# A change to a kernel

A Trainium2 kernel in Tile for eight cores. Each change is traced through the code before it is run; then its result is given, and at the end why.

## The inputs

From the reference program:

~~~python
D_MODEL = 1024
BATCH = 1
SEQ = 256
DEPTH = 2
N_MIXERS = 2
ALPHA = (2 * DEPTH) ** 0.25
BETA = (8 * DEPTH) ** -0.25
LN_EPS = 1e-5
D_FF = 2816
GM_WIDTH = 3 * D_MODEL
GM_CHUNK = 128
GM_GROUPS = 16
GM_GCH = GM_WIDTH // GM_GROUPS
HEAD_DIM = 64
N_HEADS = D_MODEL // HEAD_DIM
N_KV = 4
HPG = N_HEADS // N_KV
CMP_BLOCK = 32
CMP_STRIDE = 16
CMP_HIDDEN = 256
SLC_BLOCK = 64
SLC_TOP = 16
WINDOW = 512
Q_BLOCK = 128
ROPE_THETA = 10000.0
NEG = -1e30
NSA_COLS = N_HEADS * HEAD_DIM + 6 * N_KV * HEAD_DIM + 3 * N_HEADS
kernel_name = 'hybrid_gmlp_nsa_macaron_deepnorm'
_first_inputs = setup_float32
_narrow_inputs = setup_float32
_drawn_inputs = setup_float32
def setup_float32(seed: int = 0) -> dict:
    key = jax.random.key(0)
    kx, k0, k1 = jax.random.split(key, 3)
    out = {'x': jax.random.normal(kx, (BATCH, SEQ, D_MODEL), jnp.float32)}
    out.update(_layer(k0, 'l0_', 0))
    out.update(_layer(k1, 'l1_', 1))
    return out
def setup_float32(seed=0):
    import zlib
    import numpy as np
    out = dict(_first_inputs(seed))
    spreads = {}
    factors = {'l0_ln1_g': 5.372,
     'l0_ln1_b': 5.1,
     'l0_gm_ln_g': 8.0,
     'l0_gm_ln_b': 8.0,
     'l0_ln2_g': 5.856,
     'l0_ln2_b': 5.371,
     'l0_ln3_g': 5.567,
     'l0_ln3_b': 5.403,
     'l1_ln1_g': 5.599,
     'l1_ln1_b': 5.219,
     'l1_nsa_cmp_pe_k': 8.0,
     'l1_nsa_cmp_w1_k': 2.751,
     'l1_nsa_cmp_pe_v': 19.074,
     'l1_ln2_g': 28.674,
     'l1_ln2_b': 27.176,
     'l1_ln3_g': 31.964,
     'l1_ln3_b': 30.361}
    for name, (base, spread) in spreads.items():
        noise = np.random.default_rng([zlib.crc32(name.encode()), seed]).standard_normal(out[name].shape)
        drawn = base * np.exp(spread * noise) if base else spread * noise
        out[name] = __import__('jax').numpy.asarray(drawn.astype(out[name].dtype))
    for name, factor in factors.items():
        out[name] = (out[name] * factor).astype(out[name].dtype)
    return out
def setup_float32(seed=0):
    out = dict(_narrow_inputs(seed))
    wider = {'l1_ln2_g': 4.68, 'l1_ln2_b': 4.68, 'l1_ln3_g': 6.34, 'l1_ln3_b': 6.35}
    for name, times in wider.items():
        mean = out[name].mean()
        out[name] = (mean + times * (out[name] - mean)).astype(out[name].dtype)
    return out
def setup_float32(seed=0):
    import zlib
    import numpy as np
    out = dict(_drawn_inputs(seed))
    spreads = {}
    factors = {}
    for name, (base, spread) in spreads.items():
        noise = np.random.default_rng([zlib.crc32(name.encode()), seed]).standard_normal(out[name].shape)
        drawn = base * np.exp(spread * noise) if base else spread * noise
        out[name] = __import__('jax').numpy.asarray(drawn.astype(out[name].dtype))
    for name, factor in factors.items():
        out[name] = (out[name] * factor).astype(out[name].dtype)
    return out
def setup_inputs():
    return {k: jnp.asarray(v).astype(jnp.bfloat16) for k, v in setup_float32(0).items()}
~~~

## The kernel

This version passes the check below.

~~~python
import math
import ml_dtypes
import numpy as np
import concourse.bass as bass
from concourse import mybir
BF = mybir.dt.bfloat16
FH = mybir.dt.float16
F32 = mybir.dt.float32
ACT = mybir.ActivationFunctionType
ALU = mybir.AluOpType
AX = mybir.AxisListType
ENG = mybir.EngineType
GROUPS = [list(range(8))]
ALPHA = 4.0 ** 0.25
EPS = 1e-5
NSUB = 6
GMW = 3072
CORES = ("core_a", "core_b", "hbm")
def input_shard_spec():
    spec = {}
    for l in (0, 1):
        for f in (1, 2):
            spec[f"l{l}_ffn{f}_w_out"] = (CORES, None)
    spec["l0_gm_ln_g"] = (CORES,)
    spec["l0_gm_ln_b"] = (CORES,)
    spec["l0_gm_w_s"] = (CORES, None, None)
    spec["l0_gm_b_s"] = (CORES, None)
    spec["l0_gm_w_out"] = (CORES, None)
    spec["l1_nsa_w_out"] = (CORES, None)
    return spec
def _consts():
    p = np.arange(128)
    n = np.arange(16)
    eye = np.eye(128, dtype=np.float32)
    causal = np.where(p[None, :] <= p[:, None], 0.0, -1e30).astype(np.float32)
    tril = (p[None, :] <= p[:, None]).astype(np.float32)
    cm = []
    for x in (0, 1):
        ok = ((16 * n + 31)[None, :] <= (128 * x + p)[:, None]) & (n < 15)[None, :]
        cm.append(np.where(ok, 0.0, -1e30).astype(np.float32))
    ce = np.concatenate([eye, 0.5 * eye, 0.25 * eye], axis=1)
    cb = np.concatenate([causal, causal.T, cm[0], cm[1]], axis=1)
    ct = np.zeros((128, 256 + 512 + 32), np.float32)
    ct[0:16, 0:128], ct[0:16, 128:256] = cm[0].T, cm[1].T
    for q in range(4):
        ct[q, 256 + 128 * q:384 + 128 * q] = 1.0
    for q in range(2):
        ct[4 + q, 768 + 16 * q:784 + 16 * q] = 1.0
    bm = ((p[:, None] % 16) == (p[None, :] % 16)).astype(np.float32) / 8.0
    cs = np.concatenate([bm, np.full((128, 1), -0.5)], axis=1)
    ep = np.zeros((3, 130), np.float32)
    ep[:, 0:128] = 1.0
    left = np.float32(EPS)
    for q in range(3):
        hi = np.float32(ml_dtypes.bfloat16(left))
        ep[q, 129] = hi
        left = np.float32(left - hi)
    freq = (10000.0 ** (-np.arange(32, dtype=np.float32) / np.float32(32))).astype(np.float32)
    cols = []
    for x in (0, 1):
        ang = (128 * x + p).astype(np.float32)[:, None] * freq[None, :]
        c, s = np.cos(ang), np.sin(ang)
        cols += [c, c, -s, s]
    angc = (16 * n + 31).astype(np.float32)[None, :] * freq[p % 32][:, None]
    cols += [np.cos(angc), np.sin(angc)]
    cols.append((p >= 31).astype(np.float32)[:, None])
    cf = np.concatenate(cols, axis=1).astype(np.float32)
    bf = ml_dtypes.bfloat16
    return dict(ce=ce.astype(bf), cb=cb.astype(bf), ct=ct.astype(bf), ep=ep.astype(bf), tr=tril.astype(bf),
                cs=cs.astype(np.float32), cf=cf)
ONCE = {"ra", "rb", "hx", "hq", "gsq", "gz", "wgt", "rr", "k1", "k2"}
ONCE |= {t + x for x in "01" for t in ("part", "gv", "gu", "rt", "qT", "sig", "nm", "nmr", "pT", "pTc", "oT")}
NSA_ORDER = "LALALALAAAhLAAAAAAAABABBBBABAhBAAABgBABBBAA" + "MBBBBLMBBMgBBMBMhNBhBBMCCC" + "CCCNCCCNCCNCCN"
NEED = {0: 0, 1: 3, 2: 11, 3: 17, 4: 26, 5: 35}
PACE = {("R", 0, 0): 4.2, ("G", 0, 0): 1.4, ("R", 0, 1): 2.8, ("S", 1, 0): 3.9, ("G", 0, 1): 1.4, ("R", 1, 0): 1.6, ("S", 1, 1): 4.5,
        ("R", 1, 1): 3.9, ("R", 2, 0): 4.6, ("R", 2, 1): 4.9, ("R", 3, 0): 4.8, ("R", 3, 1): 1.0, ("G", 3, 1): 9}
FFN_AT = {-1: 1, 3: 1, 6: 1, 10: 1, 12: 1}
AT = {0: {0: 1, 1: 1, 4: 1, 8: 1, 10: 1}, 1: {-1: 1, 1: 1, 4: 1, 5: 1, 7: 1, 8: 1}, 2: FFN_AT, 3: FFN_AT, 5: {-1: 1, 13: 1}, (2, 0): {-1: 1, 5: 1, 8: 1, 10: 1, 12: 1}}
class Kern:
    def __init__(self, tc, ins, outs):
        self.tc, self.nc, self.ins, self.out = tc, tc.nc, ins, outs[0]
    def mm(self, out, lhsT, rhs, start, stop):
        return self.nc.tensor.matmul(out, lhsT, rhs, start=start, stop=stop)
    def ps(self, shape, dt=F32, tag="mm"):
        return self.psum[tag].tile(shape, dt, name=tag, tag=tag)
    def wk(self, shape, dt, tag):
        pool = self.work1 if tag in ONCE else self.work
        return pool.tile(shape, dt, name=tag, tag=tag)
    def load(self, out, in_):
        d = self.nc.sync.dma_start(out=out, in_=in_)
        if self.gate is not None:
            info = mybir.DependencyInfo(mybir.DependencyClass.Sync, mybir.DependencyReason.DATA)
            self.tc.add_manual_dep(d.ins, self.gate.ins.name, info, reason="paced load")
    def release(self, budget, gate, upto=0):
        self.gate = gate
        while self.loads and (budget >= self.loads[0][0] - 0.5 or self.nload - len(self.loads) < upto):
            cost, go = self.loads.pop(0)
            go()
            budget -= cost
        self.gate = None
    def ffn_chunks(self, l, f):
        ins, pid = self.ins, self.pid
        src = ins[f"l{l}_ffn{f}_w_in"].rearrange("(a p) f -> p a f", p=128)
        s2 = ins[f"l{l}_ffn{f}_w_out"]
        def win(a, q):
            def go():
                if (a, q) == (0, 0):
                    self.w[f"ffn{l}{f}"] = (self.fw.tile([128, 8, 2, 352], BF, name="wi", tag="wi"),
                                            self.fw.tile([128, 3, 1024], BF, name="wo", tag="wo"))
                wi = self.w[f"ffn{l}{f}"][0]
                self.load(wi[:, a:a + 4, q, :], src[:, a:a + 4, bass.ds(pid * 352 + 2816 * q, 352)])
            return go
        def wo01():
            self.load(self.w[f"ffn{l}{f}"][1][:, 0:2, :], s2[0:256, :].rearrange("(a p) f -> p a f", p=128))
        def wo2():
            self.load(self.w[f"ffn{l}{f}"][1][0:96, 2, :], s2[256:352, :])
        return [(1.1, win(0, 0)), (1.1, win(0, 1)), (1.1, win(4, 0)), (1.1, win(4, 1)), (1.6, wo01), (0.6, wo2)]
    def gm_chunks(self):
        ins, pp, pid = self.ins, self.pers, self.pid
        wv = pp.tile([128, 8, 384], BF, name="gwv")
        wu = pp.tile([128, 8, 384], BF, name="gwu")
        wgo = pp.tile([96, 4, 1024], BF, name="gwo")
        ws = pp.tile([128, 2, 128], BF, name="gws")
        gG = pp.tile([128, 384], BF, name="gG")
        gB = pp.tile([128, 384], BF, name="gB")
        bsr = pp.tile([128, 2, 128], BF, name="bsr")
        self.nc.gpsimd.memset(bsr[:], 0.0)
        src = ins["l0_gm_w_in"].rearrange("(a p) f -> p a f", p=128)
        self.w["gm"] = (wv, wu, wgo, ws, gG, gB, bsr)
        self.small_gm = [
            lambda: (self.load(self.kt["tr"][:], self.kd["tr"][:, :]),
                     self.load(bsr[0:1, :, :], ins["l0_gm_b_s"][:, :].unsqueeze(0))),
            lambda: (self.load(ws[:], ins["l0_gm_w_s"].rearrange("g t s -> t g s")),
                     self.load(gG[:], ins["l0_gm_ln_g"][:].partition_broadcast(128))),
            lambda: None,
            lambda: None,
            lambda: self.load(gB[:], ins["l0_gm_ln_b"][:].partition_broadcast(128))]
        def win(w, a, off):
            return lambda: self.load(w[:, a:a + 4, :], src[:, a:a + 4, bass.ds(pid * 384 + off, 384)])
        return [(1.2, win(wv, 0, 3072)), (1.2, win(wv, 4, 3072)), (1.2, win(wu, 0, 0)), (1.2, win(wu, 4, 0)), (2.4, lambda: self.load(wgo[:], ins["l0_gm_w_out"].rearrange("(a p) f -> p a f", p=96)))]
    def nsa_chunks(self):
        ins, pp, pid = self.ins, self.pers, self.pid
        wn = pp.tile([128, 8, 648], BF, name="wn")
        src = ins["l1_nsa_w_in"].rearrange("(a p) f -> p a f", p=128)
        grp = pid // 2
        w1 = pp.tile([128, 2, 16, 256], BF, name="w1")
        w2 = pp.tile([128, 2, 2, 64], BF, name="w2")
        pe = pp.tile([16, 2, 128], BF, name="pe")
        wno = pp.tile([128, 1024], BF, name="wno")
        self.w["nsa"] = (wn, w1, w2, pe, wno)
        def q():
            self.load(wn[:, :, 0:128], src[:, :, bass.ds(pid * 128, 128)])
            self.load(wn[:, :, 384:390], src[:, :, bass.ds(pid * 6 + 2560, 6)])
        def kv(j, c0):
            return lambda: self.load(wn[:, :, c0:c0 + 64], src[:, :, bass.ds(grp * 64 + 1024 + 256 * j, 64)])
        self.small_nsa = []
        for k, c in enumerate("kv"):
            self.small_nsa += [
                lambda k=k, c=c: self.load(pe[:, k, :], ins[f"l1_nsa_cmp_pe_{c}"].rearrange("(j l) d -> j (l d)", l=2)),
                lambda k=k, c=c: self.load(w2[:, k], ins[f"l1_nsa_cmp_w2_{c}"].rearrange("(b p) d -> p b d", p=128))]
        for c in ("cb", "ct", "cf"):
            self.small_nsa.append(lambda c=c: self.load(self.kt[c][:], self.kd[c][:, :]))
        def cw(k, h):
            s1 = ins[f"l1_nsa_cmp_w1_{'kv'[k]}"].rearrange("(j l) d h -> (l d) j h", l=2)
            return lambda: self.load(w1[:, k, h:h + 8, :], s1[:, h:h + 8, :])
        kvs = [(0.75, kv(j, c0)) for j, c0 in ((0, 392), (1, 520), (2, 128), (4, 192), (3, 256), (5, 320))]
        return [(1.6, cw(0, 0)), (1.6, cw(0, 8))] + kvs[:2] + [(1.9, q)] + kvs[2:] + [(1.6, cw(1, 0)), (1.6, cw(1, 8))] + \
            [(0.8, lambda: self.load(wno[:], ins["l1_nsa_w_out"][:, :]))]
    def lnp_load(self, i, w):
        src = self.ins[f"l{i // 3}_ln{i % 3 + 1}_{w}"].rearrange("(g c) -> g c", c=128)
        self.load(self.lnp[:, 2 * i + "gb".index(w), :], src.unsqueeze(1).broadcast_to([8, 16, 128]))
    def setup(self):
        nc, ins, pp = self.nc, self.ins, self.pers
        self.gate = None
        self.w = {}
        kc = _consts()
        kd = {k: nc.inline_tensor(v, name="k" + k) for k, v in kc.items()}
        self.kd = kd
        kt = {k: pp.tile(list(v.shape), F32 if v.dtype == np.float32 else BF, name="t" + k) for k, v in kc.items()}
        self.kt = kt
        ce, cs, self.cb, self.cf = kt["ce"], kt["cs"], kt["cb"], kt["cf"]
        self.lnp = pp.tile([128, 12, 128], BF, name="lnp")
        xt = pp.tile([128, 2, 1024], BF, name="xt")
        xres = pp.tile([128, 2, 128], BF, name="xres")
        x = ins["x"]
        nc.sync.dma_start(out=xt[:, 0, :], in_=x[0, 0:128, :])
        self.pid = nc.sync.partition_id()
        nc.scalar.dma_start(out=ce[:], in_=kd['ce'][:, :])
        nc.scalar.preload_act_table(ACT.Silu)
        f01 = self.ffn_chunks(0, 1)
        for _, go in f01:
            go()
        nc.sync.dma_start(out=xt[:, 1, :], in_=x[0, 128:256, :])
        for X in (0, 1):
            nc.sync.dma_start(
                out=xres[:, X, :],
                in_=x[0][bass.ds(self.pid * 16 + 128 * X, 16), :].rearrange("t (g c) -> g t c", c=128))
        nc.sync.dma_start(out=cs[:], in_=kd['cs'][:, :])
        nc.sync.dma_start(out=kt['ep'][:], in_=kd['ep'][:, :])
        for w in "gb":
            self.lnp_load(0, w)
        bigs = self.gm_chunks()
        for l, f in ((0, 2), (1, 1)):
            bigs += self.ffn_chunks(l, f)
        bigs += self.nsa_chunks() + self.ffn_chunks(1, 2)
        small = list(self.small_gm)
        for q in range(1, NSUB):
            small += [lambda q=q, w=w: self.lnp_load(q, w) for w in "gb"]
            if q == 2:
                small += self.small_nsa
        self.loads = []
        for c, go in bigs:
            pair = [go] + small[:1]
            small = small[1:]
            self.loads.append((c + 0.2 * (len(pair) - 1), lambda pair=pair: [f() for f in pair]))
        self.nload = len(self.loads)
        self.ident = ce[:, 0:128]
        self.halfI = ce[:, 128:256]
        self.quartI = ce[:, 256:384]
        self.identh = pp.tile([128, 128], FH, name="identh")
        self.causal = self.cb[:, 0:128]
        self.causalT = self.cb[:, 128:256]
        self.cmask = [self.cb[:, 256 + 16 * X:272 + 16 * X] for X in (0, 1)]
        ct = kt["ct"]
        self.cmaskT = [ct[0:16, 128 * X:128 * X + 128] for X in (0, 1)]
        self.rowsel = [ct[:, 256 + 128 * q:384 + 128 * q] for q in range(4)]
        self.rowselc = [ct[:, 768 + 16 * q:784 + 16 * q] for q in range(2)]
        self.tril = kt["tr"][:]
        self.bm = cs[:, 0:128]
        self.mhalf = cs[:, 128:129]
        self.ep1 = kt["ep"][:, 0:128]
        self.epsc = kt["ep"][:, 128:130]
        cf = self.cf
        self.cos = [cf[:, 128 * X:128 * X + 64] for X in (0, 1)]
        self.sin = [cf[:, 128 * X + 64:128 * X + 128] for X in (0, 1)]
        self.cosc = cf[:, 256:272]
        self.sinc = cf[:, 272:288]
        self.anym = cf[:, 288:289]
        def zt(shape, name, dt=BF, val=0.0):
            t = pp.tile(shape, dt, name=name)
            nc.gpsimd.memset(t[:], val)
            return t
        if NSUB > 4:
            self.KC2 = pp.tile([128, 2, 256], BF, name="KC2")
            self.hk = zt([128, 2, 16], "hk", FH)
            self.hv = zt([128, 2, 16], "hv", FH)
            self.Kc = zt([128, 2, 16], "Kc", FH)
            self.VC = zt([16, 65], "VC", BF, 1.0)
            self.nmr = [zt([128, 128], f"nmr{X}") for X in (0, 1)]
            self.KS = zt([128, 2, 2, 256], "KS", FH)
            self.VS = zt([128, 2, 2, 65], "VS", BF, 1.0)
        for t in self.gst:
            nc.gpsimd.memset(t[:, 8, 0:1], 0.0)
            nc.gpsimd.memset(t[:, 8, 1:2], EPS * GMW * GMW)
        warm = pp.tile([128, 512], BF, name="warm")
        nc.vector.memset(warm[:], 0.0)
        self.warm = warm
        self.heat(10)
        nc.vector.tensor_copy(self.identh[:], self.ident)
        self.xt, self.xres = xt, xres
        self.x0T = pp.tile([128, 2, 8, 128], BF, name="x0T")
        self.res = [None, None]
    def heat(self, n):
        wp = self.ps([128, 512])
        for _ in range(n):
            self.mm(wp[:], self.warm[:, 0:128], self.warm[:], True, True)
    def xT0(self, X):
        nc = self.nc
        for h in range(2):
            tp = self.ps([128, 4, 128], BF, "s")
            for g in range(4):
                nc.tensor.transpose(tp[:, g, :], self.xt[:, X, (4 * h + g) * 128:(4 * h + g + 1) * 128], self.ident)
            if h == 0:
                nc.vector.tensor_copy(self.x0T[:, X, 0:4, :], tp[:])
            else:
                nc.scalar.copy(self.x0T[:, X, 4:8, :], tp[:])
    def split_residual(self, xf, X):
        nc = self.nc
        hi = self.wk([128, 128], BF, f"rhi{X}")
        lo = self.wk([128, 128], BF, f"rlo{X}")
        nc.scalar.mul(hi[:], xf, ALPHA)
        nc.vector.scalar_tensor_tensor(lo[:], xf, ALPHA, hi[:], ALU.mult, ALU.subtract)
        self.res[X] = (hi, lo)
    def xs(self, i, X, g):
        if i == 0:
            return self.x0T[:, X, g, :]
        a = self.ag[i - 1][X][:, g // 4]
        q = g % 4
        if i in (1, 4):
            return a.rearrange("p r (t g) -> p (r t) g", g=4)[:, :, q]
        return a[:, :, q * 16:(q + 1) * 16]
    def bcast(self, pairs, **kw):
        sem = self.sems[self.nsem]
        self.nsem += 1
        n = sum(self.cc.remote_dma_broadcast_einops(d, s, remote_sem=sem, **kw) for d, s in pairs)
        self.cc.wait_inc(sem, n, acquire=[d for d, _ in pairs])
    def rsdt(self, i):
        return FH if i < 5 else BF
    def rsv(self, i, X):
        ap = self.rs[i][X][:]
        return ap if i < 5 else ap.bitcast(BF)
    def out_proj(self, i, X, terms):
        nc = self.nc
        part = self.wk([128, 1024], self.rsdt(i), f"part{X}")
        o = [self.ps([128, 256]) for _ in range(4)]
        nt = len(terms)
        first = nt - 1 if nt == 3 else nt // 2
        e = 2
        order = [(n, k) for n in range(e) for k in range(first)] + [(n, k) for n in range(e) for k in range(first, nt)]
        order += [(n, k) for n in range(e, 4) for k in range(nt)]
        sem = self.sems[self.nsem]
        self.nsem += 1
        inc = 0
        rs = self.rsv(i, X)
        for q, (n, k) in enumerate(order):
            l, r = terms[k]
            self.mm(o[n][:], l, r[:, n * 256:(n + 1) * 256], k == 0, k == nt - 1)
            if k == nt - 1:
                c = n * 256
                if n % 2 or (n and (i, X) == (4, 0)):
                    g = nc.scalar.copy(part[:, c:c + 256], o[n][:])
                else:
                    nc.vector.tensor_copy(part[:, c:c + 256], o[n][:])
                if n % 2:
                    hf = n // 2
                    inc += self.cc.remote_dma_broadcast_einops(
                        rs[64 * hf:64 * hf + 64], part[:, 512 * hf:512 * hf + 512], remote_sem=sem,
                        rearrange="R (S t) (g c) -> S (g t) R c", sizes={"t": 16, "g": 4})
            if q % 2 and q < len(order) - 1:
                yield
        self.cc.wait_inc(sem, inc, acquire=[rs])
        self.release(PACE.get(("R", i, X), 9), g)
    def hmul(self, h, hT, b, tanh=False):
        nc = self.nc
        m = (128, 128, 96)[b]
        sg = self.wk([128, 128], F32, "sg")
        if tanh:
            nc.scalar.activation(sg[0:m], h[0][0:m], ACT.Tanh, scale=0.5)
            nc.vector.scalar_tensor_tensor(sg[0:m], sg[0:m], 1.0, h[0][0:m], ALU.add, ALU.mult)
            nc.vector.tensor_mul(hT[0:m, b, :], sg[0:m], h[1][0:m])
            return
        nc.scalar.activation(sg[0:m], h[0][0:m], ACT.Silu)
        nc.vector.tensor_mul(hT[0:m, b, :], sg[0:m], h[1][0:m])
    def ffn(self, i, X, l, f):
        wi, wo = self.w[f"ffn{l}{f}"]
        hT = self.wk([128, 3, 128], BF, f"hT{X}")
        for b in range(3):
            m = (128, 128, 96)[b]
            h = [self.ps([128, 128]), self.ps([128, 128])]
            for q in range(2):
                for g in range(8):
                    self.mm(h[q][0:m, :], wi[:, g, q, b * 128:b * 128 + m], self.xs(i, X, g), g == 0, g == 7)
                    if g == 3 or (g == 7 and q == 0):
                        yield
            self.hmul(h, hT, b, i == 5)
            yield
        terms = [(hT[0:m, b, :], wo[0:m, b, :]) for b, m in enumerate((128, 128, 96))]
        yield from self.out_proj(i, X, terms)
    def ffn0_in(self, X, a):
        wi, _ = self.w["ffn01"]
        if a == 0:
            self.h0 = getattr(self, "h0", {})
            self.h0[X] = [self.ps([128, 2, 128], F32, t) for t in (("mm", "mm", "mm"), ("mm", "mm", "y"))[X]]
        for q in range(2):
            for b in range(3):
                m = (128, 128, 96)[b]
                for g in range(a, a + 4):
                    self.mm(self.h0[X][b][0:m, q, :], wi[:, g, q, b * 128:b * 128 + m], self.xs(0, X, g),
                            g == 0 and q == 0, g == 7 and q == 1)
    def ffn0_out(self, X):
        _, wo = self.w["ffn01"]
        hT = self.wk([128, 3, 128], BF, f"hT{X}")
        for b in range(3):
            self.hmul([self.h0[X][b][:, q, :] for q in (0, 1)], hT, b)
        yield from self.out_proj(0, X, [(hT[0:m, b, :], wo[0:m, b, :]) for b, m in enumerate((128, 128, 96))])
    def gm_pre(self):
        nc = self.nc
        wv, wu, wgo, ws, gG, gB, bsr = self.w["gm"]
        wm = self.pers.tile([128, 2, 128], BF, name="gwm")
        self.gwT = self.pers.tile([128, 2, 128], BF, name="gwT")
        for g in range(2):
            nc.vector.tensor_mul(wm[:, g, :], ws[:, g, :], self.tril)
        tp = self.ps([128, 2, 128], BF, "s")
        for g in range(2):
            nc.tensor.transpose(tp[:, g, :], wm[:, g, :], self.ident)
        nc.vector.tensor_copy(self.gwT[:], tp[:])
        self.one0 = self.pers.tile([128, 96], BF, name="one0")
        nc.gpsimd.memset(self.one0[:], 0.0)
        nc.gpsimd.memset(self.one0[0:1, :], 1.0)
    def gm(self, i, X):
        nc = self.nc
        wv, wu, wgo, ws, gG, gB, bsr = self.w["gm"]
        vp = self.ps([128, 384])
        for g in range(8):
            self.mm(vp[:], self.xs(i, X, g), wv[:, g, :], g == 0, g == 7)
            if g == 3:
                yield
        v = self.wk([128, 384], F32, f"gv{X}")
        st = self.wk([128, 2], F32, f"gst{X}")
        sq = self.wk([128, 384], F32, "gsq")
        nc.scalar.activation(v[:], vp[:], ACT.Gelu_apprx_tanh, accum_out=st[:, 0:1])
        gt = nc.vector.scalar_tensor_tensor(sq[:], v[:], float(GMW), v[:], ALU.mult, ALU.mult, accum_out=st[:, 1:2])
        self.bcast([(self.gst[X][:, 0:8, :], st[:])], repeat="R p f -> S p R f")
        vg = self.wk([128, 384], FH, "gz")
        nc.gpsimd.tensor_mul(vg[:], v[:], gG[:])
        self.release(PACE[("S", i, X)], gt)
        yield
        u = self.wk([96, 4, 128], F32, f"gu{X}")
        for j in range(4):
            if (j, X) == (0, 0):
                self.gm_pre()
            if j % 2 == 0:
                up = self.ps([96, 2, 128])
            for g in range(8):
                self.mm(up[:, j % 2, :], wu[:, g, j * 96:(j + 1) * 96], self.xs(i, X, g), g == 0, g == 7)
                if j == 2 and g == 3:
                    yield
            if j % 2:
                nc.scalar.activation(u[:, j - 1:j + 1, :], up[:], ACT.Gelu_apprx_tanh)
            if j == 1:
                s2 = self.wk([128, 2], F32, "gs2")
                nc.vector.tensor_reduce(s2[:], self.gst[X][:].rearrange("p r k -> p k r"), AX.X, ALU.add)
                va = self.wk([128, 1], F32, "gva")
                nc.vector.scalar_tensor_tensor(va[:], s2[:, 0:1], s2[:, 0:1], s2[:, 1:2], ALU.mult, ALU.subtract, reverse1=True)
                rs = self.wk([128, 1], F32, "grs")
                nc.gpsimd.tensor_tensor(rs[:], va[:], self.mhalf, ALU.pow)
                ns = self.wk([128, 1], F32, "gns")
                nc.vector.tensor_scalar(ns[:], s2[:, 0:1], -1.0, None, ALU.mult)
            if j == 2:
                wS = self.wk([128, 2, 128], FH, "gwS")
                wM = self.wk([128, 2, 128], FH, "gwM")
                nc.vector.tensor_scalar(wS[:], self.gwT[:], rs[:, 0:1], float(GMW), ALU.mult, ALU.mult)
                nc.vector.tensor_scalar(wM[:], self.gwT[:], rs[:, 0:1], ns[:, 0:1], ALU.mult, ALU.mult)
            if j < 3:
                yield
        sp = self.ps([96, 4, 128])
        for j in range(4):
            cs = slice(j * 96, (j + 1) * 96)
            self.mm(sp[:, j, :], gB[:, cs], self.gwT[:, j // 2, :], j == 0, False)
            self.mm(sp[:, j, :], self.one0[:], bsr[:, j // 2, :], False, False)
        yield
        for j in range(4):
            cs = slice(j * 96, (j + 1) * 96)
            self.mm(sp[:, j, :], vg[:, cs], wS[:, j // 2, :], False, False)
            self.mm(sp[:, j, :], gG[:, cs], wM[:, j // 2, :], False, j == 3)
        yield
        if X == 1:
            nc.scalar.preload_act_table(ACT.Silu)
        uv = self.wk([96, 4, 128], BF, f"guv{X}")
        for j in (0, 2):
            nc.vector.tensor_mul(uv[:, j:j + 2, :], sp[:, j:j + 2, :], u[:, j:j + 2, :])
        self.heat(2)
        yield
        yield from self.out_proj(i, X, [(uv[:, j, :], wgo[:, j, :]) for j in range(4)])
    def nsa_pre(self, part):
        nc, pp = self.nc, self.pers
        wn, w1, w2, pe, wno = self.w["nsa"]
        if part == 0:
            self.peT = pp.tile([128, 2, 16], BF, name="peT")
            self.cbias = pp.tile([128, 4], F32, name="cbias")
            tp = self.ps([128, 2, 16], BF, "s")
            for k in range(2):
                nc.tensor.transpose(tp[:, k, :], pe[:, k, :], self.ident[0:16, 0:16])
            nc.vector.tensor_copy(self.peT[:], tp[:])
            self.w2kd = pp.tile([128, 2, 2, 64], BF, name="w2kd")
            self.w2kr = pp.tile([128, 2, 2, 64], BF, name="w2kr")
            self.w2v = pp.tile([128, 2, 64], BF, name="w2v")
            nc.gpsimd.tensor_scalar(self.w2v[:], w2[:, 1], 0.5, 0.0, ALU.mult, ALU.add)
            for h in range(2):
                nc.gpsimd.tensor_scalar(self.w2kd[:, :, h, :], w2[:, 0], 0.5, 0.0, ALU.mult, ALU.add)
                nc.gpsimd.tensor_scalar(self.w2kr[:, :, h, 0:32], w2[:, 0, :, 32:64], -0.5, 0.0, ALU.mult, ALU.add)
                nc.gpsimd.tensor_scalar(self.w2kr[:, :, h, 32:64], w2[:, 0, :, 0:32], 0.5, 0.0, ALU.mult, ALU.add)
        else:
            for c0 in (392, 520):
                nc.gpsimd.tensor_copy(wn[:, :, c0 + 64:c0 + 128], wn[:, :, c0:c0 + 64])
    def nsa_bias(self, part):
        nc = self.nc
        w1 = self.w["nsa"][1]
        bp = self.ps([128, 2], F32, "s")
        for hb in range(2):
            for j in range(16):
                self.mm(bp[:, hb:hb + 1], w1[:, part, j, hb * 128:(hb + 1) * 128], self.peT[:, part, j:j + 1], j == 0, j == 15)
        nc.vector.tensor_copy(self.cbias[:, 2 * part:2 * part + 2], bp[:])
    def nsa(self, i, X):
        nc = self.nc
        wn, w1, w2, pe, wno = self.w["nsa"]
        pr = self.ps([128, 512])
        for g in range(8):
            self.mm(pr[:, 0:390], self.xs(i, X, g), wn[:, g, 0:390], g == 0, g == 7)
            if g % 4 == 3:
                yield "p"
        rt = self.wk([128, 3, 128], FH, f"rt{X}")
        ra = self.wk([128, 4, 64], F32, "ra")
        rb = self.wk([128, 4, 64], F32, "rb")
        pv = pr[:, 0:256].rearrange("p (h d) -> p h d", d=64)
        cb = self.cos[X].unsqueeze(1).broadcast_to([128, 4, 64])
        sb = self.sin[X].unsqueeze(1).broadcast_to([128, 4, 64])
        nc.vector.tensor_tensor(ra[:], pv, cb, ALU.mult)
        nc.vector.tensor_tensor(rb[:, :, 0:32], pv[:, :, 32:64], sb[:, :, 0:32], ALU.mult)
        nc.vector.tensor_tensor(rb[:, :, 32:64], pv[:, :, 0:32], sb[:, :, 32:64], ALU.mult)
        yield "r"
        nc.vector.tensor_add(rt[:, 0, :].rearrange("p (h d) -> p h d", d=64), ra[:, 0:2, :], rb[:, 0:2, :])
        for h in range(2):
            nc.vector.tensor_add(rt[:, 1:3, 64 * h:64 * h + 64], ra[:, 2:4, :], rb[:, 2:4, :])
        yield "r"
        kc = self.ps([128, 2, 128])
        for k in range(2):
            for g in range(8):
                self.mm(kc[:, k, :], wn[:, g, 392 + 128 * k:520 + 128 * k], self.xs(i, X, g), g == 0, g == 7)
            if k == 0:
                yield "k"
        nc.scalar.copy(self.KC2[0:64, :, 128 * X:128 * X + 128], kc[0:64])
        if X == 0:
            nc.scalar.copy(self.KC2[64:128, :, 0:127], kc[64:128, :, 1:128])
        else:
            nc.scalar.copy(self.KC2[64:128, :, 127:255], kc[64:128])
        yield "v"
        n0, cnt = ((0, 7), (7, 8))[X]
        hp = self.ps([128, 4, 16])
        for k in range(2):
            for hb in range(2):
                for j in range(16):
                    a = 16 * n0 + 2 * j
                    self.mm(hp[:, 2 * k + hb, 0:cnt], w1[:, k, j, hb * 128:(hb + 1) * 128],
                            self.KC2[:, k, a:a + 16 * (cnt - 1) + 1:16], j == 0, j == 15)
            if k == 0:
                nc.scalar.copy(self.VS[:, :, X, 0:64], pr[:, 256:384].rearrange("p (b d) -> p b d", d=64))
                sig = self.wk([128, 3, 2], F32, f"sig{X}")
                nc.scalar.activation(sig[:], pr[:, 384:390].rearrange("p (h b) -> p b h", b=3), ACT.Tanh, scale=0.5)
                nc.gpsimd.tensor_scalar(sig[:], sig[:], 0.5, 0.5, ALU.mult, ALU.add)
                if X == 0:
                    nc.gpsimd.tensor_scalar(sig[:, 0, :], sig[:, 0, :], self.anym, 0.0, ALU.mult, ALU.add)
                yield "c"
                tq = self.ps([128, 128], FH, "s")
                nc.tensor.transpose(tq[:], rt[:, 0, :], self.identh[:])
                tp = self.ps([128, 2, 128], FH)
                for s in range(2):
                    nc.tensor.transpose(tp[:, s, :], rt[:, 1 + s, :], self.identh[:])
                qT = self.wk([128, 128], FH, f"qT{X}")
                nc.scalar.mul(qT[:], tq[:], 0.125)
                ks = slice(128 * X, 128 * X + 128)
                for h in range(2):
                    nc.scalar.copy(self.KS[64 * h:64 * h + 64, :, h, ks], tp[64 * h:64 * h + 64])
                yield "t"
        hx = self.wk([128, 4, 16], F32, "hx")
        hq = self.wk([128, 4, 16], F32, "hq")
        c4 = (slice(None), slice(None), slice(0, cnt))
        nc.vector.tensor_tensor(hx[c4], hp[c4], self.cbias[:].unsqueeze(2).to_broadcast([128, 4, cnt]), ALU.add)
        nc.vector.scalar_tensor_tensor(hq[c4], hx[c4], 0.044715, hx[c4], ALU.mult, ALU.mult)
        nc.vector.scalar_tensor_tensor(hq[c4], hq[c4], 1.0, hx[c4], ALU.add, ALU.mult)
        nc.scalar.activation(hq[c4], hq[c4], ACT.Tanh, scale=0.7978845608028654)
        yield "d"
        nc.vector.scalar_tensor_tensor(self.hk[:, :, n0:n0 + cnt], hq[:, 0:2, 0:cnt], 1.0, hx[:, 0:2, 0:cnt], ALU.add, ALU.mult)
        nc.vector.scalar_tensor_tensor(self.hv[:, :, n0:n0 + cnt], hq[:, 2:4, 0:cnt], 1.0, hx[:, 2:4, 0:cnt], ALU.add, ALU.mult)
        yield "d"
        nk = 128 * (X + 1)
        nm = self.wk([128, 6], BF, f"nm{X}")
        sc = []
        for b in range(2):
            sc.append(self.ps([128, 2, 256]))
            for h in range(2):
                self.mm(sc[b][:, h, 0:nk], qT[:], self.KS[:, b, h, 0:nk], h == 0, False)
            self.mm(sc[b][:, :, nk - 128:nk], self.ident, self.causal.unsqueeze(1).broadcast_to([128, 2, 128]), False, True)
            if b == 0:
                nc.vector.tensor_reduce(nm[:, 0:2], sc[0][:, :, 0:nk], AX.X, ALU.max, negate=True)
                yield "s"
        yield "S"
        pT = self.wk([128, 2, 4, 128], BF, f"pT{X}")
        sTs = {}
        def key_major():
            nc.vector.tensor_reduce(nm[:, 2:4], sc[1][:, :, 0:nk], AX.X, ALU.max, negate=True)
            for kb in range(X, -1, -1):
                sT = sTs[kb] = self.ps([128, 4, 128])
                for b in range(2):
                    for h in range(2):
                        q = 2 * b + h
                        self.mm(sT[:, q, :], self.KS[:, b, h, kb * 128:kb * 128 + 128], qT[:], q == 0, False)
                if kb == X:
                    self.mm(sT[:], self.ident, self.causalT.unsqueeze(1).broadcast_to([128, 4, 128]), False, False)
        if X == 0:
            key_major()
            yield "q"
        ck = self.ps([128, 2, 16])
        for q, wq in enumerate((self.w2kd, self.w2kr)):
            for hb in range(2):
                self.mm(ck[:, q, :], wq[:, hb].rearrange("p h d -> p (h d)"), self.hk[:, hb, :], q == 0 and hb == 0,
                        q == 1 and hb == 1)
        cv = self.ps([16, 64], F32, "s")
        for hb in range(2):
            self.mm(cv[:], self.hv[:, hb, :], self.w2v[:, hb, :], hb == 0, hb == 1)
        k1 = self.wk([128, 16], F32, "k1")
        k2 = self.wk([128, 16], F32, "k2")
        nc.vector.tensor_mul(k1[:], ck[:, 0, :], self.cosc)
        nc.vector.tensor_mul(k2[:], ck[:, 1, :], self.sinc)
        for h in range(2):
            hs = slice(64 * h, 64 * h + 64)
            nc.vector.tensor_add(self.Kc[hs, h, :], k1[hs], k2[hs])
        nc.scalar.copy(self.VC[:, 0:64], cv[:])
        yield "k"
        if X == 1:
            key_major()
            yield "q"
        scc = self.ps([128, 2, 16], F32, "s")
        for h in range(2):
            self.mm(scc[:, h, :], qT[:], self.Kc[:, h, :], h == 0, False)
        self.mm(scc[:], self.ident, self.cmask[X].unsqueeze(1).broadcast_to([128, 2, 16]), False, True)
        nc.vector.tensor_reduce(nm[:, 4:6], scc[:], AX.X, ALU.max, negate=True)
        yield "c"
        nr = self.ps([6, 128], F32, "s")
        self.mm(nr[:], nm[:], self.ident, True, True)
        nmr = self.nmr[X]
        nc.scalar.copy(nmr[0:6, :], nr[:])
        sTc = self.ps([16, 2, 128])
        for h in range(2):
            self.mm(sTc[:, h, :], self.Kc[:, h, :], qT[:], h == 0, False)
        self.mm(sTc[:], self.ident[0:16, 0:16], self.cmaskT[X].unsqueeze(1).broadcast_to([16, 2, 128]), False, False)
        yield "m"
        for kb in range(X, -1, -1):
            for q in range(4):
                self.mm(sTs[kb][:, q, :], self.rowsel[q], nmr[:], False, q == 3)
            nc.scalar.activation(pT[:, kb], sTs[kb][:], ACT.Exp)
            if kb:
                yield "e"
        for h in range(2):
            self.mm(sTc[:, h, :], self.rowselc[h], nmr[:], False, h == 1)
        pTc = self.wk([16, 2, 128], BF, f"pTc{X}")
        nc.scalar.activation(pTc[:], sTc[:], ACT.Exp)
        yield "e"
        o = self.ps([128, 3, 2, 65])
        for kb in range(X, -1, -1):
            for b in range(2):
                for h in range(2):
                    self.mm(o[:, 1 + b, h, :], pT[:, kb, 2 * b + h, :], self.VS[:, b, kb, :], kb == X and b == 0 and h == 0, False)
        yield "o"
        for h in range(2):
            self.mm(o[:, 0, h, :], pTc[:, h, :], self.VC[:], False, h == 1)
        r = self.wk([128, 3, 2], F32, "rr")
        nc.vector.reciprocal(r[:], o[:, :, :, 64])
        nc.vector.tensor_mul(r[:], r[:], sig[:])
        yield "w"
        wo = self.wk([128, 3, 2, 64], FH, "wgt")
        nc.vector.tensor_tensor(wo[:], o[:, :, :, 0:64], r[:].unsqueeze(3).to_broadcast([128, 3, 2, 64]), ALU.mult)
        yield "w"
        op = self.ps([128, 128])
        for b in range(3):
            self.mm(op[:], wo[:, b].rearrange("p h d -> p (h d)"), self.identh[:], b == 0, b == 2)
        oT = self.wk([128, 128], FH, f"oT{X}")
        nc.vector.tensor_copy(oT[:], op[:])
        yield "O"
        yield from self.out_proj(i, X, [(oT[:], wno[:])])
    def ln(self, i, X, last):
        nc = self.nc
        y = self.ps([128, 128], F32, "y")
        hi, lo = self.res[X]
        self.mm(y[:], self.ident, hi[:], True, False)
        self.mm(y[:], self.ident, lo[:], False, False)
        yield
        lam = self.ident if i in (1, 4) else self.quartI if i == 5 else self.halfI
        rs = self.rsv(i, X)
        for r in range(8):
            self.mm(y[:], lam, rs[:, r, :], False, r == 7)
        if last:
            yield
        bst = self.wk([128, 6], F32, "bst")
        sums = self.wk([128, 2], F32, "sums")
        nc.vector.bn_stats(bst[:], y[:])
        nc.vector.bn_aggr(sums[:], bst[:])
        nc.vector.scalar_tensor_tensor(sums[:, 1:2], sums[:, 0:1], sums[:, 0:1], sums[:, 1:2], ALU.mult, ALU.add)
        st = self.ps([128, 2], F32, "s")
        self.mm(st[:], self.ep1, self.epsc, True, False)
        yield
        self.mm(st[:], self.bm, sums[:], False, True)
        mu = self.wk([128, 1], F32, "mu")
        nc.vector.tensor_copy(mu[:], st[:, 0:1])
        va = self.wk([128, 1], F32, "va")
        nc.vector.scalar_tensor_tensor(va[:], mu[:], mu[:, 0:1], st[:, 1:2], ALU.mult, ALU.subtract, reverse1=True)
        rstd = self.wk([128, 1], F32, "rstd")
        nc.gpsimd.tensor_tensor(rstd[:], va[:], self.mhalf, ALU.pow)
        z = self.wk([128, 128], F32, "z")
        nc.vector.scalar_tensor_tensor(z[:], y[:], mu[:, 0:1], self.lnp[:, 2 * i, :], ALU.subtract, ALU.mult)
        yield
        xb = self.wk([128, 128], BF if last else FH, "xbl" if last else "xb")
        nc.vector.scalar_tensor_tensor(xb[:], z[:], rstd[:, 0:1], self.lnp[:, 2 * i + 1, :], ALU.mult, ALU.add)
        if last:
            for h, eng in ((0, nc.scalar), (1, nc.sync)):
                c = slice(512 * h, 512 * h + 512)
                self.bcast([(self.fin[X][:, c], xb[64 * h:64 * h + 64, :])], repeat="R (g t) c -> S (R t) (g c)", sizes={"g": 4, "t": 16})
                eng.dma_start(out=self.out[0, X * 128:(X + 1) * 128, c], in_=self.fin[X][:, c])
            return
        yield
        tp = self.ps([128, 128], FH, "s")
        nc.tensor.transpose(tp[:], xb[:], self.identh[:])
        xo = self.wk([128, 2, 64], FH, f"xo{X}")
        tv = tp[:].rearrange("c (h f) -> c h f", h=2)
        if (i, X) == (0, 1):
            gt = nc.scalar.copy(xo[:].rearrange("c h (t g) -> c h g t", g=4), tv.rearrange("c h (g t) -> c h g t", g=4))
        elif i in (0, 3):
            gt = nc.vector.tensor_copy(xo[:].rearrange("c h (t g) -> c h g t", g=4), tv.rearrange("c h (g t) -> c h g t", g=4))
        elif (i, X) in ((1, 0), (4, 1)):
            gt = nc.scalar.copy(xo[:], tv)
        else:
            gt = nc.vector.tensor_copy(xo[:], tv)
        ag = self.ag[i][X]
        self.bcast([(ag[:, h], xo[:, h, :]) for h in (0, 1)], repeat="R p f -> S p R f")
        self.release(PACE.get(("G", i, X), 0), gt)
        yield
        xf = self.wk([128, 128], F32, "xf")
        nc.vector.scalar_tensor_tensor(xf[:], z[:], rstd[:, 0:1], self.lnp[:, 2 * i + 1, :], ALU.mult, ALU.add)
        self.split_residual(xf[:], X)
        yield
    def stage(self, i, X):
        if X == 0:
            self.release(0, None, NEED[i])
        if i == 1:
            return self.gm(i, X)
        if i == 4:
            return self.nsa(i, X)
        return self.ffn(i, X, i // 3, 1 + (i % 3) // 2)
    def run(self):
        nc = self.nc
        def weave(main, side, at):
            for k in [-1] + list(range(99)):
                if k >= 0 and next(main, 0) == 0:
                    break
                for _ in range(at.get(k, 0)):
                    next(side, None)
            for _ in side:
                pass
        last = NSUB - 1
        self.xT0(0)
        self.ffn0_in(0, 0)
        self.ffn0_in(0, 4)
        weave(self.ffn0_out(0), iter(()), {})
        self.split_residual(self.xres[:, 0, :], 0)
        self.xT0(1)
        self.split_residual(self.xres[:, 1, :], 1)
        weave(self.ffn(0, 1, 0, 1), self.ln(0, 0, last == 0), AT[0])
        nc.scalar.preload_act_table(ACT.Gelu_apprx_tanh)
        table = {3: ACT.Exp}
        for i in range(1, NSUB):
            at = AT.get(i)
            if i == 4:
                gens = {"L": self.ln(3, 1, False), "A": self.stage(4, 0), "B": self.stage(4, 1), "M": self.ln(4, 0, last == 4)}
                if last > 4:
                    gens["C"], gens["N"] = self.stage(5, 0), self.ln(4, 1, False)
                for c in NSA_ORDER + "CN" * 30 + "M" * 2:
                    if c in "gh":
                        self.heat(" gh".index(c))
                    elif c in gens:
                        next(gens[c], None)
            else:
                if i == 5:
                    self.heat(2)
                else:
                    weave(self.stage(i, 0), self.ln(i - 1, 1, False), AT.get((i, 0), at))
                if i == 2 and last > 3:
                    self.nsa_pre(0)
                if i == 3 and last > 3:
                    self.release(0, None, 21)
                    self.nsa_pre(1)
                    self.nsa_bias(0)
                weave(self.stage(i, 1), self.ln(i, 0, i == last), at)
                if i == 3 and last > 3:
                    self.release(0, None, NEED[4])
                    self.nsa_bias(1)
            if i in table and i < last:
                nc.scalar.preload_act_table(table[i])
        self.heat(4)
        for _ in self.ln(last, 1, True):
            pass
    def go(self):
        tc, nc = self.tc, self.nc
        with tc.sbuf_pool(name="pers", bufs=1) as self.pers, tc.sbuf_pool(name="work", bufs=2) as self.work, \
                tc.sbuf_pool(name="fw", bufs=3) as self.fw, tc.sbuf_pool(name="work1", bufs=1) as self.work1, \
                tc.psum_pool(name="pmm", bufs=5) as pmm, tc.psum_pool(name="py", bufs=1) as py, \
                tc.psum_pool(name="psm", bufs=2) as psm:
            self.psum = {"mm": pmm, "y": py, "s": psm}
            pp = self.pers
            two = [[pp.tile([128, 8, 128], FH, name=f"rs{i}{X}") for X in (0, 1)] for i in range(2)]
            self.rs = [two[i % 2] for i in range(NSUB)]
            twog = [[pp.tile([128, 2, 8, 64], FH, name=f"ag{i}{X}") for X in (0, 1)] for i in range(2)]
            self.ag = [twog[i % 2] for i in range(NSUB - 1)]
            self.fin = [pp.tile([128, 1024], BF, name=f"fin{X}") for X in (0, 1)]
            self.gst = [pp.tile([128, 9, 2], F32, name=f"gstr{X}") for X in (0, 1)]
            shared = [t[:] for row in two for t in row] + [t[:, h] for row in twog for t in row for h in (0, 1)] + [t[:, 512 * h:512 * h + 512] for t in self.fin for h in (0, 1)]
            n = 4 * NSUB + 2
            if NSUB > 1:
                shared += [t[:, 0:8, :] for t in self.gst]
                n += 2
            with tc.collective(replica_groups=GROUPS, shared_outs=shared, sems=n) as self.cc:
                self.sems, self.nsem = self.cc.sems, 0
                with tc.manual_schedule(engines={ENG.PE, ENG.Activation, ENG.DVE, ENG.Pool, ENG.SP}):
                    self.setup()
                    self.run()
def kernel(tc, ins, outs):
    Kern(tc, ins, outs).go()
~~~

## The check

Each version is built for the chip and then run in the instruction-level simulator with its race detector on. The run must end, and the outputs must be finite and agree with the reference within bounds. A version can fail by a data race, a semaphore race, a deadlock, NaN or inf, wrong values, a read of memory that it has not written, or a refusal by the build. The simulator fills memory that was never written with NaN and refuses most reads of bytes that still belong to an earlier tile. Tile gives a tile its slot at its first write; tiles of one tag take their slots in the order in which the code first writes them, while other ready work may be reordered; a deadlock over slots is found when the kernel is built.

## Change 1, to the kernel above

~~~diff
--- before.py
+++ after.py
@@ -72,7 +72,7 @@
 ONCE |= {t + x for x in "01" for t in ("part", "gv", "gu", "rt", "qT", "sig", "nm", "nmr", "pT", "pTc", "oT")}
 NSA_ORDER = "LALALALAAAhLAAAAAAAABABBBBABAhBAAABgBABBBAA" + "MBBBBLMBBMgBBMBMhNBhBBMCCC" + "CCCNCCCNCCNCCN"
 NEED = {0: 0, 1: 3, 2: 11, 3: 17, 4: 26, 5: 35}
-PACE = {("R", 0, 0): 4.2, ("G", 0, 0): 1.4, ("R", 0, 1): 2.8, ("S", 1, 0): 3.9, ("G", 0, 1): 1.4, ("R", 1, 0): 1.6, ("S", 1, 1): 4.5,
+PACE = {("R", 0, 0): 4.2, ("G", 0, 0): 1.4, ("R", 0, 1): 2.8, ("S", 1, 0): 3.9, ("G", 0, 1): 1.4, ("R", 1, 0): 1.6, ("S", 1, 1): 3.2,
         ("R", 1, 1): 3.9, ("R", 2, 0): 4.6, ("R", 2, 1): 4.9, ("R", 3, 0): 4.8, ("R", 3, 1): 1.0, ("G", 3, 1): 9}
 FFN_AT = {-1: 1, 3: 1, 6: 1, 10: 1, 12: 1}
 AT = {0: {0: 1, 1: 1, 4: 1, 8: 1, 10: 1}, 1: {-1: 1, 1: 1, 4: 1, 5: 1, 7: 1, 8: 1}, 2: FFN_AT, 3: FFN_AT, 5: {-1: 1, 13: 1}, (2, 0): {-1: 1, 5: 1, 8: 1, 10: 1, 12: 1}}
@@ -274,13 +274,16 @@
                 nc.vector.tensor_copy(self.x0T[:, X, 0:4, :], tp[:])
             else:
                 nc.scalar.copy(self.x0T[:, X, 4:8, :], tp[:])
-    def split_residual(self, xf, X):
-        nc = self.nc
-        hi = self.wk([128, 128], BF, f"rhi{X}")
-        lo = self.wk([128, 128], BF, f"rlo{X}")
-        nc.scalar.mul(hi[:], xf, ALPHA)
-        nc.vector.scalar_tensor_tensor(lo[:], xf, ALPHA, hi[:], ALU.mult, ALU.subtract)
-        self.res[X] = (hi, lo)
+    def split_residual(self, xf, X, parts="hl"):
+        nc = self.nc
+        if "h" in parts:
+            hi = self.wk([128, 128], BF, f"rhi{X}")
+            lo = self.wk([128, 128], BF, f"rlo{X}")
+            nc.scalar.mul(hi[:], xf, ALPHA)
+            self.res[X] = (hi, lo)
+        if "l" in parts:
+            hi, lo = self.res[X]
+            nc.vector.scalar_tensor_tensor(lo[:], xf, ALPHA, hi[:], ALU.mult, ALU.subtract)
     def xs(self, i, X, g):
         if i == 0:
             return self.x0T[:, X, g, :]
@@ -380,13 +383,16 @@
         self.gwT = self.pers.tile([128, 2, 128], BF, name="gwT")
         for g in range(2):
             nc.vector.tensor_mul(wm[:, g, :], ws[:, g, :], self.tril)
-        tp = self.ps([128, 2, 128], BF, "s")
-        for g in range(2):
-            nc.tensor.transpose(tp[:, g, :], wm[:, g, :], self.ident)
-        nc.vector.tensor_copy(self.gwT[:], tp[:])
+        self.wm = wm
         self.one0 = self.pers.tile([128, 96], BF, name="one0")
         nc.gpsimd.memset(self.one0[:], 0.0)
         nc.gpsimd.memset(self.one0[0:1, :], 1.0)
+    def gm_tr(self):
+        nc = self.nc
+        tp = self.ps([128, 2, 128], BF, "s")
+        for g in range(2):
+            nc.tensor.transpose(tp[:, g, :], self.wm[:, g, :], self.ident)
+        nc.vector.tensor_copy(self.gwT[:], tp[:])
     def gm(self, i, X):
         nc = self.nc
         wv, wu, wgo, ws, gG, gB, bsr = self.w["gm"]
@@ -394,6 +400,8 @@
         for g in range(8):
             self.mm(vp[:], self.xs(i, X, g), wv[:, g, :], g == 0, g == 7)
             if g == 3:
+                if X == 0:
+                    self.gm_pre()
                 yield
         v = self.wk([128, 384], F32, f"gv{X}")
         st = self.wk([128, 2], F32, f"gst{X}")
@@ -407,8 +415,8 @@
         yield
         u = self.wk([96, 4, 128], F32, f"gu{X}")
         for j in range(4):
-            if (j, X) == (0, 0):
-                self.gm_pre()
+            if (j, X) == (1, 0):
+                self.gm_tr()
             if j % 2 == 0:
                 up = self.ps([96, 2, 128])
             for g in range(8):
@@ -687,6 +695,8 @@
                 self.bcast([(self.fin[X][:, c], xb[64 * h:64 * h + 64, :])], repeat="R (g t) c -> S (R t) (g c)", sizes={"g": 4, "t": 16})
                 eng.dma_start(out=self.out[0, X * 128:(X + 1) * 128, c], in_=self.fin[X][:, c])
             return
+        if (i, X) == (4, 0):
+            self.heat(2)
         yield
         tp = self.ps([128, 128], FH, "s")
         nc.tensor.transpose(tp[:], xb[:], self.identh[:])
@@ -731,8 +741,9 @@
         self.ffn0_in(0, 0)
         self.ffn0_in(0, 4)
         weave(self.ffn0_out(0), iter(()), {})
-        self.split_residual(self.xres[:, 0, :], 0)
+        self.split_residual(self.xres[:, 0, :], 0, "h")
         self.xT0(1)
+        self.split_residual(self.xres[:, 0, :], 0, "l")
         self.split_residual(self.xres[:, 1, :], 1)
         weave(self.ffn(0, 1, 0, 1), self.ln(0, 0, last == 0), AT[0])
         nc.scalar.preload_act_table(ACT.Gelu_apprx_tanh)
~~~

### Trace

1. The diff, hunk by hunk.
 - `PACE[("S", 1, 1)]` drops from 4.5 to 3.2. It sets how many entries of `self.loads` are popped in `gm(1,1)`, and so where the later DMA loads are traced.
 - `split_residual` gains `parts`. It touches tags `rhi{X}`/`rlo{X}` and `self.res[X]`.
 - `gm_pre` loses its transpose, which moves to `gm_tr` (tag "s" PSUM, `gwT`, `self.wm`).
 - `gm`: `gm_pre` moves to g == 3 for X == 0, and `gm_tr` runs at (j, X) == (1, 0).
 - `ln`: `heat(2)` for (4, 0), taking one "mm" PSUM slot.
 - `run`: the h part goes before `xT0(1)` and the l part after it.

2. Residual split. With "h", `hi` and `lo` are created, `nc.scalar.mul(hi[:], xf, ALPHA)` is traced and `self.res[0] = (hi, lo)` is stored. With "l", the pair is fetched and `lo` is written from `xres[:, 0, :]` and `hi`. Does anything read `lo` in between? `xT0(1)` reads only `xt` and `ident`. `ln(0,0)`, the first reader of `lo`, is traced in the later weave. The default "hl" runs both branches in order. Closed.

3. `gm_pre` earlier. It reads `ws` and `tril`. Are those loaded by then? `tr` rides with entry 0 and `ws` with entry 1 of `self.loads`, and `stage(1,0)` runs `release(0, None, 3)` before the generator starts. `one0` is memset in `gm_pre`, and its first reader is the `sp` group. `self.wm` is set at g == 3 and read at j == 1, when `gm_tr` writes `gwT`. `gwT` is first read at j == 2 by `wS`. Closed by that order. The "s" tile has two buffers, and its reader, the copy to `gwT`, follows at once.

4. `heat(2)` in `ln(4,0)`. It sits in M's fourth step, after `xb`. In `NSA_ORDER` the fourth M comes after 20 B's. Counting the yields of `nsa(4,1)` (p p r r k v c t d d s S k q c m e e o w), B has traced the `o` tile and the reciprocal. `sTs` and `sTc` have been read by their Exp activations, so of B's "mm" tiles only `o` is still needed. Five slots exist, and `wp` needs no reader. It closes.

5. The PACE change needs the list counted. `gm_chunks` gives entries 0-4, ffn02 5-10, ffn11 11-16, nsa 17-28, ffn12 29-34: 35 entries, which agrees with `NEED[5]`. The nsa entries are 17, 18 = `cw(0,0)`, `cw(0,8)`; 19, 20 = two kv; 21 = `q`; 22-25 = four kv; 26, 27 = `cw(1,0)`, `cw(1,8)`; 28 = `wno`. There are 22 small loads (5 + 2 + 2 + 7 + 6), so entries 0-21 cost 0.2 more.
 Costs: 0-3 are 1.4 each; 4 is 2.6; 5-8 are 1.3; 9 is 1.8; 10 is 0.8; 11-14 are 1.3; 15 is 1.8; 16 is 0.8; 17, 18 are 1.8; 19, 20 are 0.95; 21 is 2.1; 22-25 are 0.75; 26, 27 are 1.6; 28 is 0.8; 29 is 1.1.

6. Releases before the change point, with the rule `budget >= self.loads[0][0] - 0.5`.
 - R00 4.2: entries 0-2.
 - G00 1.4 (side step at k = 10, before main's out_proj ends): entry 3.
 - R01 2.8: entry 4.
 - S10 3.9: entries 5, 6, 7.
 - G01 1.4: entry 8.
 - R10 1.6: entry 9, since 1.6 >= 1.3.
 Ten entries are out in both versions.

7. Releases from there, old code.
 - S11 4.5: 10, 11, 12, 13 (14 out).
 - R11 3.9: 14, 15, 16 (17 out).
 - R20 4.6: 17, 18, 19 (20 out).
 - R21 4.9: 20 to 24 (25 out).
 - R30 4.8: 25, 26, 27, 28 (29 out).
 - R31 1.0: 29 (30 out).
 So `cw(1,0)` and `cw(1,8)` were traced during stage (3,0). The G releases for stages 1, 2 and (3,0) default to 0, and no cost is 0.5 or less, so they release nothing.

8. Releases from there, new code.
 - S11 3.2: 10 leaves 2.4, 11 leaves 1.1, 12 leaves -0.2 (13 out).
 - R11 3.9: 13, 14 leave about 1.3, and entry 15 needs 1.3. This is a floating-point edge: `1.1 + 0.2` is slightly above 1.3, so the remainder is just below 1.3 and entry 15 stays (15 out). The other outcome would be 16 out.
 - R20 4.6: 15 leaves 2.8, 16 leaves 2.0, 17 leaves 0.2; entry 18 needs 1.3 (18 out).
 - R21 4.9: 18 leaves 3.1, 19 leaves 2.15, 20 leaves 1.2; entry 21 needs 1.6 (21 out).
 - R30 4.8: 21 leaves 2.7, then 22, 23, 24 leave 0.45, and 25 needs 0.25 (26 out).
 - `release(0, None, 21)`: nothing.
 - R31 1.0: entry 26 needs 1.1, so nothing (26 out).
 - `release(0, None, NEED[4])` with 26: 26 < 26 is false, so nothing.

9. What follows at once is `self.nsa_bias(1)`. It reads `w1[:, part, j, hb * 128:(hb + 1) * 128]` with part = 1 and j = 0..15. The only writers are `cw(1,0)` and `cw(1,8)`, entries 26 and 27. Both are still in `self.loads`; the next release large enough is `("G", 3, 1): 9`, inside `ln(3,1)` in the i == 4 loop, traced after these matmuls. Tile orders accesses as traced, so the load becomes a write after the read. Could a hidden guard catch this? The only forced release before the call is the 26 one, and it stops one entry short.

10. Is the floating-point edge decisive? Taking 16 out after R11: R20 gives 16, 17, 18 (19 out); R21 gives 19, 20, 21, 22 (23 out); R30 gives 23, 24, 25, 26 (27 out) with 0.95 left against 1.1; R31 1.0 against 1.1 fails. Entry 27 (`cw(1,8)`, j = 8..15) is still missing, so the read of unloaded weights stands on either branch.

11. What lies in those bytes? `w1` is in `pers` with `bufs=1`, and its slot was taken by the part-0 load, so the part-1 half is allocated but never filled; `nsa_bias` is its first reader. The simulator leaves never-written bytes as NaN, and the matmul would carry that into `bp`, then `cbias[:, 2:4]` and `hx`. The first event is the read itself, with NaN as its trace.

12. Other consumers under the later releases. `nsa_pre(0)` needs `pe` and `w2`, which ride on entries 9-12, out in time. `nsa_pre(1)` needs entries 19 and 20, and `nsa_bias(0)` needs 17 and 18, all out. `ffn11` is covered by `NEED[3]` = 17.

13. Weighing. The split residual, the moved transpose and the extra heat all close. The smaller pace value pushes `cw(1,*)` past `nsa_bias(1)`, and this is fixed by trace order, so it holds on every schedule. The forecast is a read of never-written SBUF in `w1[:, 1]`, with a NaN report as the nearest alternative label.

Verdict before the run: it reads memory that it has not written, or goes out of bounds (chance of passing: 4 in 100).

### Result

The version read memory that it had not written, or went out of bounds.

~~~text
concourse.bass_interp.WorkerFailure: Worker process crashed during simulation: 1 (exit code 1), 2 (exit code 1), 3 (exit code 1), 4 (exit code 1), 5 (exit code 1), 6 (exit code 1), 7 (exit code 1), 8 (exit code 1)
Worker 1 raised RuntimeError: Attempt to read data for sbuf tensor w1_171 (id: 38) accessed memory that's uninitialized
(The other workers' errors are in this exception's `raised`, and on stderr.)
~~~

## Trying a fix

Step 9 found it: the uninitialized `w1_171` (id: 38) is the `w1` that `nsa_bias(1)` reads on workers 1 to 8. The repair must force entries 26 and 27 first; `NEED[4]` as 28 does so and keeps the 3.2 pace.

~~~diff
--- before.py
+++ after.py
@@ -72,5 +72,5 @@
 ONCE |= {t + x for x in "01" for t in ("part", "gv", "gu", "rt", "qT", "sig", "nm", "nmr", "pT", "pTc", "oT")}
 NSA_ORDER = "LALALALAAAhLAAAAAAAABABBBBABAhBAAABgBABBBAA" + "MBBBBLMBBMgBBMBMhNBhBBMCCC" + "CCCNCCCNCCNCCN"
-NEED = {0: 0, 1: 3, 2: 11, 3: 17, 4: 26, 5: 35}
+NEED = {0: 0, 1: 3, 2: 11, 3: 17, 4: 28, 5: 35}
 PACE = {("R", 0, 0): 4.2, ("G", 0, 0): 1.4, ("R", 0, 1): 2.8, ("S", 1, 0): 3.9, ("G", 0, 1): 1.4, ("R", 1, 0): 1.6, ("S", 1, 1): 3.2,
         ("R", 1, 1): 3.9, ("R", 2, 0): 4.6, ("R", 2, 1): 4.9, ("R", 3, 0): 4.8, ("R", 3, 1): 1.0, ("G", 3, 1): 9}
~~~

`release(0, None, NEED[4])` now traces both `cw(1, *)` loads before `nsa_bias(1)`, on either side of the rounding edge. `("G", 3, 1): 9` then covers entries 28 to 34, which cost 7.4, so `wno` precedes its use. No tile is added. The two forced loads carry no gate but keep their queue order. The remaining risk is a fault in the moved transpose, split residual or `heat(2)` that the crash hid; their slots and order recount cleanly. Chance of passing: 90 in 100.

The patched version passed the check.

The run confirms that the patched version passes the check; it was not run on a chip. The patch cures the fault and keeps the change, but gives up the pacing gate on two loads; a larger `("R", 3, 0)` could keep it, so "must force" is too strong: both loads need only be traced before `nsa_bias(1)`. Only Worker 1's text names `w1_171`; that the other workers met the same read is inferred from the code, which is the same on every core. "`("G", 3, 1): 9` then covers" is false: `self.stage(5, 0)` has already released everything through `NEED[5]`.

## Why change 1 failed

`nsa_bias(1)` reads all of `w1[:, 1]`, so both of its loads, entries 26 and 27, must be traced before that call. With `("S", 1, 1)` at 3.2 neither is. The 4.5 budget protected this read: with it R30 released both loads, and the forced release was never enough by itself.

On a chip the matmuls would take whatever SBUF held, and `cbias[:, 2:4]` is never recomputed, so the v branch could be wrong (inferred, not run).

The trace in hindsight. The forecast was right. Steps 8 and 9 decided it.

Step 8 is false in one reason: "`1.1 + 0.2` is slightly above 1.3". In doubles that sum is exactly the double 1.3. The remainder falls below 1.3 because 3.9 - 1.3 rounds to 2.5999999999999996, and taking 1.3 again leaves 1.2999999999999996. The stated result, 15 out, stands, and step 10 showed that the other branch fails too.

Step 9 has three false reasons. The release of 26 is not the only forced one before the call; the others ask for 3, 11, 17 and 21, which is less, so they do not help. The next release that pops entries 26 and 27 is not `("G", 3, 1): 9`: `self.stage(5, 0)` runs `release(0, None, NEED[5])` as `gens` is filled, before any step of `ln(3,1)`. That is still traced after `nsa_bias(1)`, so the conclusion stands. The guard of 26 also stops two entries short, not one, since the read needs 28 entries out.

The message settles the doubt of steps 11 and 13: an uninitialized read is reported, not a NaN. The patched version passed, so no second fault showed.

To carry over. When a change alters a budget that decides how many queued loads are traced, recount the queue up to each first reader of the loaded bytes. Where the budgets no longer cover the last entry that reader needs, a forced release must: its constant is a count of entries, so it must be at least that entry's index plus one.
